# A change to a kernel

A Trainium2 kernel in raw Bass. Each change is traced through the code before it is run; then its result is given, and at the end why.

## The inputs

From the reference program:

~~~python
D_MODEL = 2048
BATCH = 1
SEQ = 256
DEPTH = 2
MIX_WIDTH = D_MODEL
MLSTM_WIDTH = MIX_WIDTH // 2
MLSTM_HEADS = 4
MLSTM_DV = MLSTM_WIDTH // MLSTM_HEADS
MLSTM_DK = MLSTM_DV // 2
MLSTM_CHUNK = 64
POOL_WIDTH = MIX_WIDTH - MLSTM_WIDTH
POOL_WINDOWS = (2, 4, 8, 16)
POOL_GROUP = POOL_WIDTH // len(POOL_WINDOWS)
EVEN_SIZES = (MLSTM_HEADS * MLSTM_DK, MLSTM_HEADS * MLSTM_DK, MLSTM_WIDTH, MLSTM_WIDTH, MLSTM_HEADS, MLSTM_HEADS, POOL_WIDTH)
EVEN_IN = sum(EVEN_SIZES)
GLA_HEADS = 4
GLA_DK_TOTAL = D_MODEL // 2
GLA_DV_TOTAL = D_MODEL
GLA_DK = GLA_DK_TOTAL // GLA_HEADS
GLA_DV = GLA_DV_TOTAL // GLA_HEADS
GLA_GATE_RANK = 16
GLA_TAU = 16.0
GLA_CHUNK = 32
ODD_SIZES = (GLA_DK_TOTAL, GLA_DK_TOTAL, GLA_DV_TOTAL, GLA_DV_TOTAL, GLA_GATE_RANK)
ODD_IN = sum(ODD_SIZES)
PEER_KEYS = 128
PEER_EXPERTS = PEER_KEYS * PEER_KEYS
PEER_HEADS = 8
PEER_QDIM = 256
PEER_HALF = PEER_QDIM // 2
PEER_TOPK = 16
PEER_BLOCK = 128
N_EVEN = (DEPTH + 1) // 2
N_ODD = DEPTH // 2
def setup_inputs(seed: int = 0) -> dict:
    key = jax.random.key(seed)
    ks = jax.random.split(key, 21)
    f32 = jnp.float32
    def nrm(k, shape, std):
        return jax.random.normal(k, shape, f32) * std
    def gain(k, shape):
        return 1.0 + 0.02 * jax.random.normal(k, shape, f32)
    return {
        'x': jax.random.normal(ks[0], (BATCH, SEQ, D_MODEL), f32),
        'e_norm': gain(ks[1], (N_EVEN, D_MODEL)),
        'e_w_in': nrm(ks[2], (N_EVEN, D_MODEL, EVEN_IN), D_MODEL ** -0.5),
        'e_b_igate': nrm(ks[3], (N_EVEN, MLSTM_HEADS), 0.1),
        'e_b_fgate': 3.0 + nrm(ks[4], (N_EVEN, MLSTM_HEADS), 0.5),
        'e_head_gain': gain(ks[5], (N_EVEN, MLSTM_WIDTH)),
        'e_w_pool': nrm(ks[6], (N_EVEN, len(POOL_WINDOWS), POOL_GROUP, POOL_GROUP), POOL_GROUP ** -0.5),
        'e_pool_scale': gain(ks[7], (N_EVEN, POOL_WIDTH)),
        'e_w_out': nrm(ks[8], (N_EVEN, MIX_WIDTH, D_MODEL), MIX_WIDTH ** -0.5),
        'o_norm': gain(ks[9], (N_ODD, D_MODEL)),
        'o_w_in': nrm(ks[10], (N_ODD, D_MODEL, ODD_IN), D_MODEL ** -0.5),
        'o_w_gate': nrm(ks[11], (N_ODD, GLA_GATE_RANK, GLA_DK_TOTAL), GLA_GATE_RANK ** -0.5),
        'o_b_gate': nrm(ks[12], (N_ODD, GLA_DK_TOTAL), 0.1),
        'o_head_gain': gain(ks[13], (N_ODD, GLA_DV_TOTAL)),
        'o_w_out': nrm(ks[14], (N_ODD, GLA_DV_TOTAL, D_MODEL), GLA_DV_TOTAL ** -0.5),
        'f_norm': gain(ks[15], (DEPTH, D_MODEL)),
        'f_w_q': nrm(ks[16], (DEPTH, D_MODEL, PEER_HEADS * PEER_QDIM), D_MODEL ** -0.5),
        'f_sub_keys': nrm(ks[17], (DEPTH, PEER_HEADS, 2, PEER_KEYS, PEER_HALF), PEER_HALF ** -0.5),
        'f_u': nrm(ks[18], (DEPTH, PEER_EXPERTS, D_MODEL), D_MODEL ** -0.5),
        'f_v': nrm(ks[19], (DEPTH, PEER_EXPERTS, D_MODEL), PEER_HEADS ** -0.5),
        'final_norm': gain(ks[20], (D_MODEL,)),
    }
def setup_inputs(seed=0):
    import zlib
    import numpy as np
    out = dict(_drawn_inputs(seed))
    spreads = {}
    factors = {'e_b_igate': 200.0, 'o_head_gain': 28.488, 'final_norm': 23.652}
    for name, (base, spread) in spreads.items():
        noise = np.random.default_rng([zlib.crc32(name.encode()), seed]).standard_normal(out[name].shape)
        drawn = base * np.exp(spread * noise) if base else spread * noise
        out[name] = jnp.asarray(drawn.astype(out[name].dtype))
    for name, factor in factors.items():
        out[name] = (out[name] * factor).astype(out[name].dtype)
    return out
~~~

## The kernel

This version passes the check below. Parts that the changes do not touch are left out, as marked.

~~~python
from contextlib import ExitStack
import concourse.bass as bass
import numpy as np
from concourse import mybir
F32 = mybir.dt.float32
F32R = mybir.dt.float32r
BF16 = mybir.dt.bfloat16
U32 = mybir.dt.uint32
ALU = mybir.AluOpType
ACT = mybir.ActivationFunctionType
AX = mybir.AxisListType
P = 128
D = 2048
T = 256
TB = T // P
KB = D // P
EPS = 1e-6
M_HEADS, M_DK, M_DV = 4, 128, 256
M_WIDTH = M_HEADS * M_DV
POOL_WINDOWS = (2, 4, 8, 16)
POOL_GROUP = 256
G_HEADS, G_DK, G_DV = 4, 256, 512
G_RANK = 16
G_TAU = 16.0
G_SUB = 16
N_KEYS = 128
HEADS = 8
TOPK = 16
ITEMS = TB * HEADS
# ... lines 30 to 36 stand in the diff
V_TURN = 8
SLAB = 1024
RING = 4
HELD = 3
NEG = -1e30
PHASES = [("qk", 0, 16), ("v", 0, 16), ("p", 0, 16), ("o", 0, 16), ("out", 0, 32), ("wq", 0, 32),
          ("u", 0, 256), ("vt", 0, 256),
          ("qk", 1, 32), ("r", 1, 32), ("v", 1, 32), ("out", 1, 32), ("wq", 1, 32),
          ("u", 1, 256), ("vt", 1, 256)]
SLAB0, _n = {}, 0
for _name, _layer, _k in PHASES:
    SLAB0[_name, _layer] = _n
    _n += _k
BLOCK0, _n = {}, 0
for _name, _layer, _k in PHASES:
    BLOCK0[_name, _layer] = _n
    if _name == "u":
        _n += DIRECT
    elif _name not in ("v", "vt", "out"):
# ... lines 56 to 68 left out
def decoder_kernel(nc, x_in, dense0, dense1, u0, u1, v_tab, keys, gains, last_gain, gates_in, w_pool, inv_count,
                   w_glow, w_gate, out):
    ctx = ExitStack()
    with ctx:
        def sb(name, shape, dt=F32):
            return ctx.enter_context(nc.sbuf_tensor(name, shape, dt))
        def S(name):
            return ctx.enter_context(nc.semaphore(name))
        spill = nc.dram_tensor("x_spill", (P, TB * D), F32).ap()
        big = sb("big", [P, 32768])
        act_hi_t = sb("act_hi_t", [P, KB, T], F32R)
        act_lo_t = sb("act_lo_t", [P, KB, T], F32R)
        ring_base = nc.sbuf_base
        w_raw = sb("w_raw", [P, RING, SLAB])
        w_lo = nc.alloc_sbuf_tensor_at("w_lo", [P, RING, SLAB], F32R, offset=ring_base)
        w_hi = sb("w_hi", [P, RING, SLAB], F32R)
        gain = sb("gain", [P, 128])
        gbias = sb("gbias", [P, 2])
        ones = sb("ones", [P, P])
        iota = sb("iota", [P, TOPK])
        iota2 = sb("iota2", [P, P, 2], BF16)
        ident = sb("ident", [P, P])
        zrow = sb("zrow", [1, P])
        epst = sb("epst", [P, 1])
        credit = sb("credit", [1, 2])
        tri01 = sb("tri01", [P, T])
# ... lines 95 to 112 stand in the diff
        s_gain = S("s_gain")
        s_consts = S("s_consts")
        s_spill = S("s_spill")
        s_reload = S("s_reload")
        s_keys = S("s_keys")
        s_out = S("s_out")
        s_hi = S("s_hi")
        s_lo = S("s_lo")
        s_used = S("s_used")
        s_evac = S("s_evac")
        s_vevac = S("s_vevac")
# ... lines 124 to 177 left out
        s_sc = S("s_sc")
        s_cvs = S("s_cvs")
        s_cexp = S("s_cexp")
        s_slots = S("s_slots")
        s_jt_ps = S("s_jt_ps")
        s_jt = S("s_jt")
        s_key1 = S("s_key1")
        s_hot1 = S("s_hot1")
        s_hot2 = S("s_hot2")
        s_hot_free = S("s_hot_free")
# ... lines 188 to 193 stand in the diff
        def at(o, n, k=None):
            a = big[:, o:o + n]
            return a if k is None else a.rearrange("p (k t) -> p k t", k=k)
        def pool_bank(j):
            return ps[:, (5, 6, 7, 2)[j // 2], T * (j % 2):T * (j % 2) + T]
        SCORES_AT, OUTPUTS_AT = (0, 1, 3, 5), (2, 4, 6, 7)
        V_BANKS = ((0, 1), (2, 7))
        O_BANK = 3
        def o_sum(h):
            return ps[:, 5 + h % 2, 0:T]
# ... lines 204 to 212 left out
        def bank(b, n=512, k=None):
            a = ps[:, b, 0:n]
            return a if k is None else a.rearrange("p (k t) -> p k t", k=k)
        def banks(b, nb):
            return ps[:, b:b + nb, :].rearrange("p b n -> p (b n)")
        G_NORM = [0, 16, 32, 48]
        G_EH, G_PS, G_OH, G_BG = 64, 72, 80, 96
# ... lines 220 to 229 left out
        def turned(j):
            b, o = j // 4 * 2, P * (j % 4)
            return ps[:, b:b + 2, o:o + P]
# ... lines 233 to 278 left out
        def _(pool):
# ... lines 280 to 318 left out
            pool.memset(credit[:, :], 0.0).then_inc(s_hot_free, 2)
            pool.wait_ge(s_hot_free, 2)
            pool.memset(credit[:, :], 0.0).then_inc(s_g, 4)
            pool.wait_ge(s_g, 4)
# ... lines 323 to 325 left out
            def whole(fill):
                for c in range(CHUNKS):
                    pool.wait_ge(s_alo, KB * fill + 2 * c + 2)
                    pool.tensor_tensor(at(HT + 512 * c, 512, 2), act_hi_t[:, 2 * c:2 * c + 2, :].bitcast(F32),
                                       act_lo_t[:, 2 * c:2 * c + 2, :].bitcast(F32), ALU.add).then_inc(s_h, 1)
# ... lines 331 to 333 left out
            pool.wait_ge(s_evac, BLOCK0["o", 0])
# ... lines 335 to 339 left out
            for g in range(4):
# ... lines 341 to 344 left out
                pool.tensor_tensor(pt, src, pt, ALU.subtract).then_inc(s_mixed, 1)
            def exponents():
# ... lines 347 to 350 left out
                pool.tensor_tensor(at(O_QE, 2048).rearrange("p (g t) -> p g t", t=G_SUB), b3,
                                   b3[:, :, mid:mid + 1].broadcast_to([P, 128, G_SUB]), ALU.subtract).then_inc(s_karg, 1)
                for g in range(T // G_SUB):
                    s0, n = g // G_PER * P, G_SUB * (g % G_PER + 1)
                    ref = G_SUB * g + mid
                    if g == 2:
                        for o, t in ((O_QX, P), (O_KX, 0)):
                            pool.tensor_tensor(at(o, 1024, 8), b8[:, :, t:t + P],
                                               b8[:, :, P - 1:P].broadcast_to([P, 8, P]), ALU.subtract).then_inc(s_karg, 1)
                    if g >= KE_BUFS:
                        pool.wait_ge(s_att_ps, att_count(g - KE_BUFS))
                    pool.tensor_tensor(ke_buf(g)[:, :, 0:n], b8[:, :, s0:s0 + n],
                                       b8[:, :, ref:ref + 1].broadcast_to([P, 8, n]), ALU.subtract).then_inc(s_karg, 1)
            for layer in range(2):
# ... lines 365 to 373 left out
                pool.memset(at(DIRECT * T, (N_KEYS - DIRECT) * T), 1.0).then_inc(s_ones, 1)
# ... lines 375 to 377 left out
                if layer == 1:
                    pool.wait_ge(s_used, SLAB0["vt", 1] + N_KEYS + RING)
# ... lines 380 to 386 left out
        def _(act):
            pending = [None]
            count = [0]
            def chain(ins):
                ins.then_inc(s_act, 1)
                count[0] += 1
                act.wait_ge(s_act, count[0])
            def hi(slot, n):
                act.wait_ge(s_landed[slot], (n // RING + 1) * 16 if isinstance(n, int) else (n - slot) * 4 + 16)
                act.activation(w_hi[:, slot, :], w_raw[:, slot, :], ACT.Copy).then_inc(s_hi, 1)
# ... lines 397 to 406 left out
            def stream(name, layer, nblocks, evac, after=None):
# ... lines 408 to 424 left out
                def last():
# ... lines 426 to 430 left out
            def block_to(name, layer, o, func=ACT.Copy, width=T, skip=0, scale=1.0, hi_part=None):
                n0 = SLAB0[name, layer]
                turnwise = [0]
                def evac(b):
                    if isinstance(b, int):
                        par = b % 2
                        dst = at(o + skip + b * width, T)
                    else:
                        par = 1 - turnwise[0] % 2
                        turnwise[0] += 1
                        dst = big[:, bass.ds(b * width + (o + skip), T)]
                    act.wait_ge(s_used, b * 2 + (n0 + 2))
                    act.activation(dst, bank(par, T), func, scale=scale).then_inc(s_evac, 1)
                return evac
            def v_groups(layer, ngroups, o, row):
                n0 = SLAB0["v", layer]
                for g in range(ngroups):
# ... lines 448 to 455 left out
                    def evac(g=g):
                        act.wait_ge(s_used, n0 + 8 * g + 8)
                        for tb in range(TB):
                            act.activation(at(o + row * tb + 512 * g, 512), bank(3 + 2 * (g % 2) + tb),
                                           ACT.Copy).then_inc(s_vevac, 1)
# ... lines 461 to 470 left out
            def deviation(k, tb):
                act.wait_ge(s_msum, TB * k + tb + 1)
                act.activation(root[:, tb:tb + 1], msum[:, tb:tb + 1], ACT.Sqrt, bias=epst[:, 0:1],
                               scale=1.0 / D).then_inc(s_root, 1)
# ... lines 475 to 481 left out
            def turned_hi(k):
                for j in range(KB):
                    if j % 4 == 0:
                        act.wait_ge(s_turned, TB * KB * k + KB + j + 4)
                    act.activation(act_hi_t[:, j, :].rearrange("p (b t) -> p b t", b=TB), turned(j), ACT.Copy,
                                   scale=gain[:, G_NORM[k] + j:G_NORM[k] + j + 1]).then_inc(s_ahi, 1)
# ... lines 488 to 505 left out
            def chunk_hi(c):
                act.activation(act_hi_t[:, 2 * c:2 * c + 2, :], at(HT + 512 * c, 512, 2), ACT.Copy).then_inc(s_ahi, 2)
            def even():
# ... lines 509 to 519 left out
                act.activation(rows(5), rows(1), ACT.Exp, scale=-1.0).then_inc(s_floor, 1)
# ... lines 521 to 530 left out
                def roots():
                    for c in range(2):
                        act.wait_ge(s_ssq_ps, c + 1)
                        act.activation(at(E_PE + 512 * c, 512), bank(3 + c), ACT.Sqrt, bias=epst[:, 0:1],
                                       scale=1.0 / M_DV).then_inc(s_hstd, 1)
                def pooled(tiles):
                    for j in tiles:
                        act.wait_ge(s_pool_ps, j // 2 * 2 + 2)
                        act.activation(at(HT + T * j, T), pool_bank(j), ACT.Copy,
                                       scale=gain[:, G_PS + j:G_PS + j + 1]).then_inc(s_pool_out, 1)
# ... lines 541 to 564 left out
            def odd():
                deviations(2)
                norm(2, SLAB0["qk", 1])
                def gl_copy():
                    act.wait_ge(s_gl_ps, 1)
                    act.activation(big[0:G_RANK, O_GLT:O_GLT + T], ps[0:G_RANK, 7, 0:T], ACT.Copy).then_inc(s_gl, 1)
                def o_root(h):
                    act.wait_ge(s_ssq_ps, 2 + h + 1)
                    act.activation(at(O_B + T * h, T), o_sum(h), ACT.Sqrt, bias=epst[:, 0:1],
                                   scale=1.0 / G_DV).then_inc(s_hstd, 1)
# ... lines 575 to 579 left out
                def k_exp(g):
                    if g == 2:
                        for o, sign in ((O_QX, 1.0), (O_KX, -1.0)):
                            act.wait_ge(s_karg, 4 if o == O_QX else 5)
                            act.activation(at(o, 1024), at(o, 1024), ACT.Exp, scale=sign / G_TAU).then_inc(s_kexp, 1)
# ... lines 585 to 587 left out
                    act.activation(ke, ke, ACT.Exp, scale=-1.0 / G_TAU).then_inc(s_kexp, 1)
                def q_exp():
                    act.wait_ge(s_karg, 1)
                    act.activation(at(O_QE, 2048), at(O_QE, 2048), ACT.Exp, scale=1.0 / G_TAU).then_inc(s_kexp, 1)
# ... lines 592 to 605 left out
                def v_evac(g):
                    act.wait_ge(s_used, SLAB0["v", 1] + 8 * g + 8)
                    for tb in range(TB):
                        act.activation(at(O_V + 2048 * tb + 512 * g, 512), bank(V_BANKS[g % 2][tb]),
                                       ACT.Copy).then_inc(s_vevac, 1)
                def o_evac(h):
                    act.wait_ge(s_o_ps, h + 1)
                    act.activation(at(O_KE + 1024 * h, 1024), banks(O_BANK, 2), ACT.Square).then_inc(s_osq, 1)
                    act.activation(at(HT + 1024 * h, 1024), banks(O_BANK, 2), ACT.Copy).then_inc(s_o, 1)
                act.wait_ge(s_evac, BLOCK0["out", 1])
# ... lines 616 to 640 left out
            def experts(layer):
# ... lines 642 to 645 left out
                def q_evac(b):
                    if isinstance(b, int):
                        par = b % 2
                    else:
                        par = 1 - q_turn[0] % 2
                        q_turn[0] += 1
                    act.wait_ge(s_used, b * 2 + (qbase + 2))
                    if not (isinstance(b, int) and b < 2 and layer == 0):
                        act.wait_ge(s_sc_ps, b + 16 * layer)
                    act.activation(at(K_QS + T * par, T), bank(par, T), ACT.Copy).then_inc(s_evac, 1)
                s_turn = [0]
                def sc_save(q):
                    if isinstance(q, int):
                        if q < 0:
                            return
                        par, head = q % 2, q // 2
                        act.wait_ge(s_sc_ps, 16 * layer + q + 2)
                        act.activation(sc[:, :, head, par, :], bank(2 + par, T, TB), ACT.Copy).then_inc(s_sc, 1)
                    else:
                        par = s_turn[0] % 2
                        s_turn[0] += 1
                        act.wait_ge(s_sc_ps, q + (16 * layer + 2))
                        src = big[:, bass.ds(q * P + K_SC, 2048 + P)]
                        dst = src.rearrange("p (a n) -> p a n", n=P)[:, 0:17:16, :]
                        act.activation(dst, bank(2 + par, T, TB), ACT.Copy).then_inc(s_sc, 1)
                stream("wq", layer, 16, q_evac, after=sc_save)
                ahead(SLAB0["u", layer])
                ubase = SLAB0["u", layer]
                def ge(b, par, first=False):
                    act.wait_ge(s_used, b * 2 + (ubase + 2))
                    dst = at(b * T, T) if isinstance(b, int) else big[:, bass.ds(b * T, T)]
                    act.activation(dst, bank(par, T), ACT.Gelu).then_inc(s_evac, 1)
                act.wait_ge(s_spill, 16 * PIECES * (layer + 1))
                ge(0, 0)
                for s in range(4):
                    hi(s, ubase + 4 + s)
                    if s % 2:
                        ge(s // 2 + 1, (s // 2 + 1) % 2)
                def u_turn(i):
                    for s in range(8):
                        hi(s % 4, i * 8 + (ubase + s))
                        if s % 2:
                            ge(i * 4 + (s // 2 - 1), (s // 2 + 1) % 2)
                with act.Fori(1, SC_FIRST - 1) as i:
                    u_turn(i)
                act.wait_ge(s_cvs, layer + 1)
                act.activation(cv[:, :, :], cv[:, :, :], ACT.Exp).then_inc(s_cexp, 1)
                u_turn(SC_FIRST - 1)
# ... lines 694 to 702 stand in the diff
                                ge(b, b % 2)
                            else:
                                inside(b, (s // 2 + 1) % 2)
                mix_turn(SC_FIRST)
                with act.Fori(SC_FIRST + 1, N_KEYS // 4) as i:
                    mix_turn(i)
                vbase = SLAB0["vt", layer]
# ... lines 710 to 717 stand in the diff
                c_hi(1, 1)
                inside(N_KEYS - 1, 1)
                hi(2, vbase + 2)
                hi(3, vbase + 3)
                def v_blocks(i, blocks):
                    for q in blocks:
                        hi(2 * q % 4, i * 2 * V_TURN + (vbase + 2 * q))
                        c_hi(i * V_TURN + q, q)
                        hi(2 * q % 4 + 1, i * 2 * V_TURN + (vbase + 2 * q + 1))
                v_blocks(0, range(2, V_TURN))
                act.wait_ge(s_mix, (N_KEYS - DIRECT) * (layer + 1))
                with act.Fori(1, N_KEYS // V_TURN - 1) as i:
                    v_blocks(i, range(V_TURN))
                i = N_KEYS // V_TURN - 1
                v_blocks(i, range(V_TURN - 4))
                for s in range(8):
                    hi(s % 4, vbase + 2 * N_KEYS - 8 + s)
                    if s < 4:
                        c_hi(N_KEYS - 4 + s, V_TURN - 4 + s)
# ... lines 737 to 743 left out
            for c in range(2):
                act.activation(at(F_OUT + D + 512 * c, 512), at(F_SCALED + 512 * c, 512), ACT.Copy,
                               scale=rroot[:, 1:2]).then_inc(s_fin_act, 1)
        @block.vector
        def _(dve):
            count = [0]
            def chain(ins):
                ins.then_inc(s_vec, 1)
                count[0] = count[0] + 1
                dve.wait_ge(s_vec, count[0])
            def lo(slot, n):
                dve.wait_ge(s_hi, n + 1)
                dve.tensor_tensor(w_lo[:, slot, :], w_raw[:, slot, :], w_hi[:, slot, :].bitcast(F32),
                                  ALU.subtract).then_inc(s_lo, 1)
            def ahead(n0):
                for s in range(RING):
                    lo(s, n0 + s)
# ... lines 761 to 771 left out
            def residual(layer):
                n0 = SLAB0["out", layer]
                for s in range(RING, 32):
                    lo(s % RING, n0 + s)
                    if s % 8 == 3:
                        g = s // 8 - 1
                        dve.wait_ge(s_used, n0 + 8 * g + 8)
                        for tb in range(TB):
                            dve.tensor_tensor(xs(tb, g), xs(tb, g), bank(OUT_BANKS[layer][g % 2][tb]),
                                              ALU.add).then_inc(s_xadd, 1)
                k = 2 * layer + 1
                for tb in range(TB):
# ... lines 784 to 787 left out
                    dve.tensor_tensor(xs(tb, 3), xs(tb, 3), bank(OUT_BANKS[layer][1][tb]), ALU.add).then_inc(s_xadd, 1)
                    deviation(k, tb)
            def deviation(k, tb):
                dve.wait_ge(s_square, 8 * k + (8 if tb else FIRST_DONE[k]))
                dve.tensor_reduce(msum[:, tb:tb + 1], ssq[:, 4 * tb:4 * tb + 4], AX.X, ALU.add).then_inc(s_msum, 1)
# ... lines 793 to 796 left out
                else:
                    chain(ins)
                    dve.tensor_scalar(diag[:, tb, :], ident[:, :], rroot[:, tb:tb + 1], None, ALU.mult).then_inc(s_diag, 1)
            def turned_lo(k, fill):
                for j in range(KB):
                    if j % 4 == 0:
                        dve.wait_ge(s_ahi, KB * fill + j + 4)
                    dve.scalar_tensor_tensor(out=act_lo_t[:, j, :].rearrange("p (b t) -> p b t", b=TB), in0=turned(j),
                                             scalar=gain[:, G_NORM[k] + j:G_NORM[k] + j + 1],
                                             in1=act_hi_t[:, j, :].bitcast(F32).rearrange("p (b t) -> p b t", b=TB),
                                             op0=ALU.mult, op1=ALU.subtract).then_inc(s_alo, 1)
# ... lines 808 to 811 left out
            def chunk_lo(fill, c):
                dve.wait_ge(s_ahi, KB * fill + 2 * c + 2)
                dve.tensor_tensor(act_lo_t[:, 2 * c:2 * c + 2, :], at(HT + 512 * c, 512, 2),
                                  act_hi_t[:, 2 * c:2 * c + 2, :].bitcast(F32), ALU.subtract).then_inc(s_alo, 2)
# ... lines 816 to 821 left out
            def even():
# ... lines 823 to 845 left out
                dve.tensor_tensor(rows(1), rows(0), rows(3), ALU.add).then_inc(s_rows, 1)
                v_groups(0, 2)
                ahead(SLAB0["p", 0])
                def masked(h):
                    dve.wait_ge(s_d_ps, h + 1)
                    dve.tensor_tensor(at(E_PE + 384 * h, 384), bank(3 + h % 2, 384), at(E_MASK, 384),
                                      ALU.add).then_inc(s_dm, 1)
                def weights(h):
# ... lines 854 to 856 left out
                    dve.scalar_tensor_tensor(out=pe_h, in0=bank(5 + h % 2, 384), scalar=M_DK ** -0.5, in1=pe_h,
                                             op0=ALU.mult, op1=ALU.mult).then_inc(s_s, 1)
                def output(h):
# ... lines 860 to 865 left out
                    dve.tensor_tensor(at(HT + 2048 + 512 * h, 512, 2), bank(7, 512, 2),
                                      stdv[:, :].unsqueeze(1).broadcast_to([P, 2, T]), ALU.mult).then_inc(s_hn, 1)
# ... lines 868 to 879 left out
                def gated(h):
                    dve.wait_ge(s_evac, BLOCK0["o", 0] + 2 * h + 2)
                    y = at(HT + 2048 + 512 * h, 512)
                    dve.tensor_tensor(y, y, at(E_SO + 512 * h, 512), ALU.mult).then_inc(s_y, 1)
# ... lines 884 to 902 left out
            def odd():
# ... lines 904 to 911 left out
                def magnitude():
                    biased(1)
                    dve.wait_ge(s_bias, 2)
                    dve.scalar_tensor_tensor(out=at(O_KE + 2048, 2048), in0=at(O_KE, 2048), scalar=-1.0,
                                             in1=at(O_KE, 2048), op0=ALU.mult, op1=ALU.max).then_inc(s_la, 1)
# ... lines 917 to 926 left out
                def q_mul():
                    dve.wait_ge(s_evac, BLOCK0["qk", 1] + 8)
                    dve.wait_ge(s_kexp, 1)
                    dve.scalar_tensor_tensor(out=at(O_QE, 2048), in0=at(O_QE, 2048), scalar=G_DK ** -0.5,
                                             in1=at(O_Q, 2048), op0=ALU.mult, op1=ALU.mult).then_inc(s_ke, 1)
                def k_mul(g):
                    if g == 2:
                        dve.wait_ge(s_kexp, 4)
                        dve.scalar_tensor_tensor(out=at(O_QX, 1024, 8), in0=at(O_QX, 1024, 8), scalar=G_DK ** -0.5,
                                                 in1=at(O_Q, 2048, 8)[:, :, P:T], op0=ALU.mult,
                                                 op1=ALU.mult).then_inc(s_ke, 1)
                        dve.wait_ge(s_kexp, 5)
                        dve.tensor_tensor(at(O_KX, 1024, 8), at(O_KX, 1024, 8), at(O_K, 2048, 8)[:, :, 0:P],
                                          ALU.mult).then_inc(s_ke, 1)
                    s0, n = g // G_PER * P, G_SUB * (g % G_PER + 1)
                    dve.wait_ge(s_evac, BLOCK0["r", 1])
                    dve.wait_ge(s_kexp, exp_count(g))
                    ke = ke_buf(g)[:, :, 0:n]
                    dve.tensor_tensor(ke, ke, at(O_K, 2048, 8)[:, :, s0:s0 + n], ALU.mult).then_inc(s_ke, 1)
                def causal():
                    dve.wait_ge(s_att_ps, T // G_SUB + 1)
                    for hp in range(2):
                        dve.tensor_tensor(at(O_ATT + 512 * hp, 512, 2), bank(3 + hp, 512, 2),
                                          tri01[:, :].unsqueeze(1).broadcast_to([P, 2, T]), ALU.mult).then_inc(s_att, 1)
                        dve.tensor_tensor(at(O_ATT + 1024 + 512 * hp, 512, 2)[:, :, P:T],
                                          bank(5 + hp, 512, 2)[:, :, P:T],
                                          tri01[:, 0:P].unsqueeze(1).broadcast_to([P, 2, P]), ALU.mult).then_inc(s_att, 1)
# ... lines 954 to 964 left out
                def head(h, half):
# ... lines 966 to 970 left out
                    for c in (2 * h + half,):
# ... lines 972 to 976 left out
                        dve.tensor_tensor(at(HT + 512 * c, 512), at(HT + 512 * c, 512), at(O_R + 512 * c, 512),
                                          ALU.mult).then_inc(s_y, 1)
# ... lines 979 to 1011 left out
            def topk_steps(i):
# ... lines 1013 to 1036 left out
                yield lambda: tk_chain(dve.tensor_tensor(
                    pick.rearrange("p (c k j) -> p c k j", c=2, j=TOPK),
                    pick.rearrange("p (c k j) -> p c k j", c=2, j=TOPK),
                    sif.rearrange("p (c j) -> p c j", c=2).unsqueeze(2).broadcast_to([P, 2, TOPK, TOPK]), ALU.mult))
                if isinstance(i, int):
                    de, dc = e12[:, :, i, :], cv[:, i, :]
                else:
                    de = e12[:, :, bass.ds(i, 1), :].rearrange("p c a k -> p c (a k)")
                    dc = cv[:, bass.ds(i, 1), :].rearrange("p a k -> p (a k)")
                yield lambda: tk_chain(dve.tensor_reduce(de, pick.rearrange("p (c k j) -> p c k j", c=2, j=TOPK), AX.X, ALU.add))
                yield lambda: tk_chain(dve.tensor_copy(dc, tv))
            def experts(layer):
                norm(2 * layer + 1, FILL["k", layer], SLAB0["wq", layer])
                ubase = SLAB0["u", layer]
                def topk_turn(item, n0, slabs):
# ... lines 1052 to 1055 left out
                    for s in slabs:
                        lo(s % 4, n0 + s)
# ... lines 1058 to 1061 left out
                with dve.Fori(1, 6) as i:
                    for s in range(RING):
                        lo(s, i * RING + (qbase + s))
                dve.wait_ge(s_sc, 16 * layer + 3)
                topk_turn(0, qbase + 24, range(8))
                ahead(ubase)
                dve.wait_ge(s_sc, 16 * (layer + 1) + 1)
                topk_turn(1, ubase, range(4, 8))
                with dve.Fori(1, ITEMS - 1) as i:
                    topk_turn(i + 1, i * 8 + ubase, range(8))
                chain(dve.tensor_copy(csum[:, :], cv[:, :, 0:1].rearrange("p i k -> p (i k)")))
                dve.tensor_tensor(cv[:, :, :], cv[:, :, :], csum[:, :].unsqueeze(2).broadcast_to([P, ITEMS, TOPK]),
                                  ALU.subtract).then_inc(s_cvs, 1)
                lo(0, ubase + 8 * (SC_FIRST - 1))
                lo(1, ubase + 8 * (SC_FIRST - 1) + 1)
                dve.wait_ge(s_cexp, layer + 1)
                chain(dve.tensor_reduce(csum[:, :], cv[:, :, :], AX.X, ALU.add))
# ... lines 1079 to 1141 stand in the diff
                    dve.wait_ge(s_chi, m + 1)
# ... lines 1143 to 1156 stand in the diff
                    for q in blocks:
                        lo(2 * q % 4, i * 2 * V_TURN + (vbase + 2 * q))
                        c_lo(i * V_TURN + q, i * V_TURN + (m0 + q), q)
                        lo(2 * q % 4 + 1, i * 2 * V_TURN + (vbase + 2 * q + 1))
                v_blocks(0, range(2, V_TURN))
                with dve.Fori(1, N_KEYS // V_TURN - 1) as i:
                    v_blocks(i, range(V_TURN))
                v_blocks(N_KEYS // V_TURN - 1, range(V_TURN - 4))
                for s in range(8):
                    lo(s % 4, vbase + 2 * N_KEYS - 8 + s)
                    if s < 4:
                        c_lo(N_KEYS - 4 + s, m0 + N_KEYS - 4 + s, V_TURN - 4 + s)
                dve.wait_ge(s_reload, 16 * PIECES * (layer + 1))
                k = 2 * layer + 2
                def add(n):
                    tb, c = BY_BANK[n]
                    if c < 2:
                        dve.wait_ge(s_used, vbase + 2 * N_KEYS - RING)
                    elif n < 7:
                        dve.wait_ge(s_ypart, 4 * layer + 1 + (n - 4) + 1)
                    else:
                        dve.wait_ge(s_used, vbase + 2 * N_KEYS)
                    dve.tensor_tensor(xs(tb, c), xs(tb, c), bank(2 * c + tb),
                                      ALU.add).then_inc(s_xadd, 1)
                for n in range(4):
                    add(n)
                if layer == 1:
                    dve.wait_ge(s_last_gain, 16)
                    dve.wait_ge(s_xadd, rows_added(k, 4))
                    for c in range(2):
                        dve.tensor_tensor(at(F_SCALED + 512 * c, 512), xs(1, c), at(F_GAIN + 512 * c, 512),
                                          ALU.mult).then_inc(s_scaled, 1)
                for n in range(4, 6):
                    add(n)
                deviation(k, 0)
                def finished(tb, c):
                    dve.scalar_tensor_tensor(out=at(F_OUT + D * tb + 512 * c, 512), in0=xs(tb, c),
                                             scalar=rroot[:, tb:tb + 1], in1=at(F_GAIN + 512 * c, 512),
                                             op0=ALU.mult, op1=ALU.mult).then_inc(s_fin, 1)
# ... lines 1196 to 1214 left out
        def _(pe):
# ... lines 1216 to 1229 left out
            def gemm(name, layer, nblocks, fill=None, between=None, strict=False):
                n0, b0 = SLAB0[name, layer], BLOCK0[name, layer]
                def blk(i, par, first=False):
                    if first and strict:
                        pe.wait_ge(s_evac, b0)
                    elif not (isinstance(i, int) and b0 + 2 * i + par < 2):
                        pe.wait_ge(s_evac, i * 2 + (b0 + par - 1))
# ... lines 1237 to 1306 left out
            def even():
# ... lines 1308 to 1319 left out
                def scores(h):
                    if h == 0:
                        pe.wait_ge(s_rows, 1)
                        pe.wait_ge(s_vevac, 4)
                        pe.wait_ge(s_evac, BLOCK0["p", 0])
# ... lines 1325 to 1337 left out
                def outputs(h):
# ... lines 1339 to 1351 left out
                    pe.matmul(ps[:, 2, T:2 * T], sel[:, h, 0:P], rows(5), start=True, stop=True).then_inc(s_num_ps, 1)
# ... lines 1353 to 1369 left out
                def blocks(name, beside):
                    b0, n0 = BLOCK0[name, 0], SLAB0[name, 0]
                    for b in range(8):
                        pe.wait_ge(s_evac, b0 + b - 1)
# ... lines 1374 to 1383 left out
            def odd():
                def low():
# ... lines 1386 to 1424 left out
                for b in range(KB):
                    pe.wait_ge(s_evac, BLOCK0["qk", 1] + b - 1)
# ... lines 1427 to 1431 left out
                for b in range(KB):
                    pe.wait_ge(s_evac, BLOCK0["r", 1] + b - 1)
# ... lines 1434 to 1459 left out
                pe.wait_ge(s_evac, BLOCK0["out", 1])
# ... lines 1461 to 1482 left out
            def experts(layer):
                pe.wait_ge(s_keys, 16 * (layer + 1))
                def key_scores(q, par=None):
                    par = q % 2 if par is None else par
                    pe.wait_ge(s_evac, q + (BLOCK0["wq", layer] + 1))
                    if not (isinstance(q, int) and q < 2):
                        pe.wait_ge(s_sc, q + 16 * layer)
                    rhs = at(K_KEYS + P * q, P) if isinstance(q, int) else big[:, bass.ds(q * P + K_KEYS, P)]
                    for tb in range(TB):
                        ins = pe.matmul(ps[:, 2 + par, P * tb:P * (tb + 1)], at(K_QS + T * par + P * tb, P), rhs,
# ... lines 1493 to 1495 left out
                ub, u0_ = BLOCK0["u", layer], SLAB0["u", layer]
                def u_turn(i, after=None):
                    for b in range(4):
                        pe.wait_ge(s_evac, i * 4 + (ub + b - 1))
# ... lines 1500 to 1504 left out
                def scatter_turn(i):
                    for b in range(4):
                        if isinstance(i, int) and b < 2:
                            pe.wait_ge(s_evac, ub + DIRECT + b - 1)
                        else:
                            pe.wait_ge(s_mix, i * 4 + ((N_KEYS - DIRECT) * layer + b - 1))
                        for half in range(2):
                            s = 2 * b + half
                            scatter(i, s)
                            half_block(s % 4, i * 8 + (u0_ + 8 * SC_FIRST + s), b % 2, half)
                def slots(s):
                    if s != 3:
                        return
                    pe.wait_ge(s_slots, layer + 1)
                    for c in range(2):
                        for tb in range(TB):
                            pe.transpose(ps[:, 3, T * c + P * tb:T * c + P * (tb + 1)],
                                         e12[:, c, HEADS * tb:HEADS * (tb + 1), :].rearrange("p h k -> p (h k)"),
                                         ident[:, :])
                    for tb in range(TB):
                        ins = pe.transpose(ps[:, 4, P * tb:P * (tb + 1)],
                                           cv[:, HEADS * tb:HEADS * (tb + 1), :].rearrange("p h k -> p (h k)"),
                                           ident[:, :])
# ... lines 1528 to 1542 stand in the diff
                u_turn(SC_FIRST - 1, slots)
                scatter_turn(0)
                with pe.Fori(1, SC_TURNS) as i:
                    scatter_turn(i)
                v0, m0 = SLAB0["vt", layer], N_KEYS * layer
                def v_piece(s, half, buf, tb, n, first=False):
                    t, c = slice(P * tb, P * (tb + 1)), slice(512 * n, 512 * (n + 1))
                    o = bank(4 * half + 2 * n + tb)
                    pe.matmul(o, act_lo_t[:, buf, t], w_hi[:, s % 4, c], start=first, stop=False, skip_group_check=True)
                    pe.matmul(o, act_hi_t[:, buf, t], w_lo[:, s % 4, c], start=False, stop=False, skip_group_check=True)
                    return pe.matmul(o, act_hi_t[:, buf, t], w_hi[:, s % 4, c], start=False, stop=False,
                                     skip_group_check=True)
                def v_blocks(i, blocks):
                    for q in blocks:
                        pe.wait_ge(s_clo, i * V_TURN + (m0 + q + 1))
                        first = isinstance(i, int) and i == 0 and q == 0
                        for half in range(2):
                            s = 2 * q + half
                            pe.wait_ge(s_lo, i * 2 * V_TURN + (v0 + s + 1))
                            if first and half:
                                pe.wait_ge(s_g, SC_TURNS * 4 * (layer + 1) + 4)
                            for n in (1, 0):
                                for tb in range(TB):
                                    if first and not half and n == 0:
                                        pe.wait_ge(s_mix, (N_KEYS - DIRECT) * (layer + 1) - 1 + tb)
# ... lines 1568 to 1570 left out
                with pe.Fori(1, N_KEYS // V_TURN - 1) as i:
                    v_blocks(i, range(V_TURN))
                v_blocks(N_KEYS // V_TURN - 1, range(V_TURN - 4))
                for s in range(8 - HELD):
                    if s < 4:
                        pe.wait_ge(s_clo, m0 + N_KEYS - 4 + s + 1)
                    pe.wait_ge(s_lo, v0 + 2 * N_KEYS - 8 + s + 1)
# ... lines 1578 to 1581 left out
                for tb in range(TB):
                    for n in range(2):
                        for s in range(8 - HELD, 8):
                            if tb == 0 and n == 0:
                                pe.wait_ge(s_lo, v0 + 2 * N_KEYS - 8 + s + 1)
# ... lines 1587 to 1648 left out
~~~

## The check

Each version is built for the chip and then run in the instruction-level simulator with its race detector on. The run must end, and the outputs must be finite and agree with the reference within bounds. A version can fail by a data race, a semaphore race, a deadlock, NaN or inf, wrong values, a read of memory that it has not written, or a refusal by the build. The simulator fills memory that was never written with NaN and refuses most reads of bytes that still belong to an earlier tile.

## Change 1, to the kernel above

~~~diff
--- before.py
+++ after.py
@@ -30,7 +30,7 @@
 DIRECT = N_KEYS // 2
 SC_TOKENS = 16
 SC_TURNS = T // SC_TOKENS
-WPARTS = 3
+WPARTS = 2
 PIECES = 8
 PIECE = KB * T // PIECES
 SC_FIRST = DIRECT // 4
@@ -95,18 +95,20 @@
         stdv_base = nc.sbuf_base
         stdv = sb("stdv", [P, T])
         diag = stdv[:, :].rearrange("p (b t) -> p b t", b=TB)
+        rstd = sb("rstd", [P, T])
+        e12 = sb("e12", [P, 2, ITEMS, TOPK])
+        cv = sb("cv", [P, ITEMS, TOPK])
+        csum = sb("csum", [P, ITEMS])
+        sb("hot_room", [P, 1008])
         key1 = nc.alloc_sbuf_tensor_at("key1", [P, 2, P, 2], BF16, offset=stdv_base)
-        rstd = sb("rstd", [P, T])
+        hot2 = nc.alloc_sbuf_tensor_at("hot2", [P, 2, 2, P], F32R, offset=stdv_base + 1024)
+        hot1 = nc.alloc_sbuf_tensor_at("hot1", [P, 2, 2, WPARTS, P], F32R, offset=stdv_base + 3072)
+        whole_w = nc.alloc_sbuf_tensor_at("whole_w", [P, 4, P], F32, offset=stdv_base + 7168)
+        assert nc.sbuf_base == stdv_base + 9216
         small = sb("small", [P, 16])
         ssq, msum, root, rroot = small[:, 0:8], small[:, 8:10], small[:, 10:12], small[:, 12:14]
-        e12_base = nc.sbuf_base
-        e12 = sb("e12", [P, 2, ITEMS, TOPK])
-        cv = sb("cv", [P, ITEMS, TOPK])
-        hot1 = nc.alloc_sbuf_tensor_at("hot1", [P, 2, WPARTS, P, 2], BF16, offset=e12_base)
-        hot2 = sb("hot2", [P, 2, P, 2], BF16)
-        csum = sb("csum", [P, ITEMS])
         jt = sb("jt", [P, 2, T], BF16)
-        jw = sb("jw", [P, T // 2, WPARTS, 2], BF16)
+        jw = sb("jw", [P, WPARTS, T], F32R)
         ps = ctx.enter_context(nc.psum_tensor("ps", [P, 8, 512], F32))
         s_x = [S(f"s_x{c}") for c in range(4)]
         s_landed = [S(f"s_landed{s}") for s in range(RING)]
@@ -188,6 +190,8 @@
         s_ones = S("s_ones")
         s_gelu = S("s_gelu")
         s_mix = S("s_mix")
+        s_part = S("s_part")
+        s_sum = S("s_sum")
         s_g = S("s_g")
         s_chi = S("s_chi")
         s_clo = S("s_clo")
@@ -694,9 +698,26 @@
                 def inside(b, par):
                     act.wait_ge(s_used, b * 2 + (ubase + 2))
                     act.activation(bank(par, T), bank(par, T), ACT.Gelu).then_inc(s_gelu, 1)
+                def weighted(i, s):
+                    act.wait_ge(s_key1, i * 8 + (8 * (SC_TURNS * layer - SC_FIRST) + s + 1))
+                    t0, b = i * SC_TOKENS + (2 * s - SC_FIRST * SC_TOKENS), s % 2
+                    for x in range(2):
+                        for c in range(WPARTS):
+                            w = jw[:, c, t0 + x:t0 + x + 1] if isinstance(i, int) else jw[:, c, bass.ds(t0 + x, 1)]
+                            ins = act.activation(hot1[:, b, x, c, :], key1[:, b, :, x], ACT.Copy, scale=w.bitcast(F32))
+                    ins.then_inc(s_hot1, 1)
+                def halves(n, k):
+                    act.wait_ge(s_hot_free, n * 2 + (SC_TURNS * 8 * layer + 2))
+                    act.wait_ge(s_g, n + (SC_TURNS * 4 * layer + 3))
+                    low = ps[:, 4 + 2 * (k % 2):6 + 2 * (k % 2), :].rearrange("p b (x c e) -> p (b x) c e", x=2, c=WPARTS)
+                    act.activation(whole_w[:, :, :], low[:, :, 1, :], ACT.Copy).then_inc(s_part, 1)
                 def mix_turn(i):
                     for s in range(8):
                         hi(s % 4, i * 8 + (ubase + s))
+                        n = i * 4 + (s // 2 - 1 - 4 * SC_FIRST)
+                        if s % 2 == 0 and not (isinstance(n, int) and n < 1):
+                            halves(n, (s // 2 - 2) % 4)
+                        weighted(i, s)
                         if s % 2:
                             b = i * 4 + (s // 2 - 1)
                             if isinstance(b, int) and b < DIRECT:
@@ -710,8 +731,11 @@
                 def c_hi(block_, buf):
                     src = at(block_ * T, T) if isinstance(block_, int) else big[:, bass.ds(block_ * T, T)]
                     act.activation(act_hi_t[:, buf, :], src, ACT.Copy).then_inc(s_chi, 1)
+                last = SC_TURNS * 4
                 hi(0, vbase)
+                halves(last - 1, 2)
                 hi(1, vbase + 1)
+                halves(last, 3)
                 act.wait_ge(s_g, SC_TURNS * 4 * (layer + 1) + 4)
                 act.wait_ge(s_used, vbase - 1)
                 c_hi(0, 0)
@@ -1079,63 +1103,66 @@
                 chain(dve.reciprocal(csum[:, :], csum[:, :]))
                 dve.tensor_tensor(cv[:, :, :], cv[:, :, :], csum[:, :].unsqueeze(2).broadcast_to([P, ITEMS, TOPK]),
                                   ALU.mult).then_inc(s_slots, 1)
-                for s in range(2, 8):
+                for s in range(2, 6):
                     lo(s % 4, ubase + 8 * (SC_FIRST - 1) + s)
                 dve.wait_ge(s_jt_ps, layer + 1)
                 dve.tensor_copy(jt[:, :, :].rearrange("p c t -> p (c t)"), bank(3))
                 chain(dve.tensor_copy(rstd[:, :], bank(4, T)))
-                pairs = rstd[:, :].rearrange("p (t x) -> p t x", x=2)
-                for c in range(WPARTS):
-                    chain(dve.tensor_copy(jw[:, :, c, :], pairs))
-                    if c < WPARTS - 1:
-                        chain(dve.tensor_tensor(pairs, pairs, jw[:, :, c, :], ALU.subtract))
+                chain(dve.tensor_copy(jw[:, 0, :], rstd[:, :]))
+                chain(dve.tensor_tensor(jw[:, 1, :], rstd[:, :], jw[:, 0, :].bitcast(F32), ALU.subtract))
                 done = SC_TURNS * layer
-                mixed0, spread0 = (N_KEYS - DIRECT) * layer, SC_TURNS * 4 * layer + 4
-                def spread(i, k, mixed):
-                    if not (isinstance(mixed, int) and mixed == mixed0):
-                        dve.wait_ge(s_mix, mixed)
-                    dve.wait_ge(s_hot_free, i * 8 + (done * 8 + 2 * (k + 1) + 2))
+                mixed0, spread0 = (N_KEYS - DIRECT) * layer, SC_TURNS * 4 * layer
+                def gathered(n, k):
+                    dve.wait_ge(s_part, n + spread0)
+                    halves = ps[:, 4 + 2 * (k % 2):6 + 2 * (k % 2), :].rearrange("p b (x c e) -> p (b x) c e", x=2, c=WPARTS)
+                    dve.tensor_tensor(whole_w[:, :, :], halves[:, :, 0, :], whole_w[:, :, :], ALU.add).then_inc(s_sum, 1)
+                def spread(n, mixed):
+                    if not (isinstance(mixed, int) and mixed == 0):
+                        dve.wait_ge(s_mix, mixed + mixed0)
+                    dve.wait_ge(s_sum, n + spread0)
                     grid = at(0, N_KEYS * T).rearrange("p (e t) -> p e t", t=T)
-                    t0 = i * SC_TOKENS + 4 * k
-                    dst = grid[:, :, t0:t0 + 4] if isinstance(i, int) else grid[:, :, bass.ds(t0, 4)]
-                    dve.tensor_tensor(dst, dst, bank(4 + k).rearrange("p (t e) -> p e t", t=4),
-                                      ALU.mult).then_inc(s_g, 1)
+                    t0 = n * 4 - 4
+                    dst = grid[:, :, t0:t0 + 4] if isinstance(n, int) else grid[:, :, bass.ds(t0, 4)]
+                    dve.tensor_tensor(dst, dst, whole_w[:, :, :].rearrange("p t e -> p e t"), ALU.mult).then_inc(s_g, 1)
                 def one_hots(i, s):
                     dve.wait_ge(s_hot_free, i * 8 + (done * 8 + s + 1))
-                    t0, p0, b = i * SC_TOKENS + 2 * s, i * (SC_TOKENS // 2) + s, s % 2
+                    t0, b = i * SC_TOKENS + 2 * s, s % 2
                     num = jt[:, :, t0:t0 + 2] if isinstance(i, int) else jt[:, :, bass.ds(t0, 2)]
-                    w = jw[:, p0:p0 + 1, :, :] if isinstance(i, int) else jw[:, bass.ds(p0, 1), :, :]
-                    w = w.rearrange("p a c x -> p (a c) x")
                     dve.tensor_tensor(key1[:, b, :, :], iota2[:, :, :], num[:, 0, :].unsqueeze(1).broadcast_to([P, P, 2]),
                                       ALU.is_equal).then_inc(s_key1, 1)
-                    dve.tensor_tensor(hot2[:, b, :, :], iota2[:, :, :], num[:, 1, :].unsqueeze(1).broadcast_to([P, P, 2]),
-                                      ALU.is_equal).then_inc(s_hot2, 1)
-                    dve.wait_ge(s_key1, i * 8 + (done * 8 + s + 1))
-                    dve.tensor_tensor(hot1[:, b, :, :, :],
-                                      key1[:, b, :, :].unsqueeze(1).broadcast_to([P, WPARTS, P, 2]),
-                                      w.unsqueeze(2).broadcast_to([P, WPARTS, P, 2]), ALU.mult).then_inc(s_hot1, 1)
-                def mix(b, par, spreads):
-                    dve.wait_ge(s_g, spreads)
-                    dve.wait_ge(s_gelu, b + ((N_KEYS - DIRECT) * layer - DIRECT + 1))
+                    dve.tensor_tensor(hot2[:, b, :, :], iota2[:, :, 0].unsqueeze(1).broadcast_to([P, 2, P]),
+                                      num[:, 1, :].unsqueeze(2).broadcast_to([P, 2, P]), ALU.is_equal).then_inc(s_hot2, 1)
+                def mix(n, par):
+                    dve.wait_ge(s_g, n + (spread0 + 3))
+                    dve.wait_ge(s_gelu, n + mixed0)
+                    b = n + (DIRECT - 1)
                     dst = at(b * T, T) if isinstance(b, int) else big[:, bass.ds(b * T, T)]
                     dve.tensor_tensor(dst, dst, bank(par, T), ALU.mult).then_inc(s_mix, 1)
                 def scatter_turn(i):
                     for s in range(8):
-                        if s % 2:
-                            b = i * 4 + (SC_FIRST * 4 + (s - 5) // 2)
-                            if not (isinstance(b, int) and b < DIRECT):
-                                mix(b, (s - 5) // 2 % 2, i * 4 + (spread0 - 2 + (s + 1) // 2))
+                        n = i * 4 + (s // 2 - 1)
+                        pair = not (isinstance(n, int) and n < 1)
+                        if isinstance(n, int) and n == 1 and s % 2:
+                            dve.wait_ge(s_evac, BLOCK0["u", layer] + DIRECT)
+                            dve.wait_ge(s_ones, layer + 1)
+                        if s % 2 and pair:
+                            mix(n, s // 2 % 2)
                         lo(s % 4, i * 8 + (ubase + 8 * SC_FIRST + s))
-                        if s in (4, 6):
-                            spread(i, (s - 4) // 2, i * 4 + (mixed0 - 2 + s // 2))
-                        elif s in (0, 2) and not isinstance(i, int):
-                            spread(i - 1, s // 2 + 2, i * 4 + (mixed0 - 2 + s // 2))
-                        one_hots(i, s)
-                dve.wait_ge(s_evac, BLOCK0["u", layer] + DIRECT)
-                dve.wait_ge(s_ones, layer + 1)
+                        if s % 2 == 0 and pair:
+                            gathered(n, (s // 2 - 2) % 4)
+                        if s % 2 and pair:
+                            spread(n, n)
+                        if s < 7:
+                            one_hots(i, s + 1)
+                        elif not (isinstance(i, int) and i == SC_TURNS - 1):
+                            one_hots(i + 1, 0)
+                one_hots(0, 0)
+                for s in range(6, 8):
+                    lo(s % 4, ubase + 8 * (SC_FIRST - 1) + s)
                 scatter_turn(0)
-                with dve.Fori(1, SC_TURNS) as i:
+                with dve.Fori(1, SC_TURNS - 1) as i:
                     scatter_turn(i)
+                scatter_turn(SC_TURNS - 1)
                 vbase = SLAB0["vt", layer]
                 m0 = N_KEYS * layer
                 def c_lo(block_, m, buf):
@@ -1143,14 +1170,17 @@
                     src = at(block_ * T, T) if isinstance(block_, int) else big[:, bass.ds(block_ * T, T)]
                     dve.tensor_tensor(act_lo_t[:, buf, :], src, act_hi_t[:, buf, :].bitcast(F32),
                                       ALU.subtract).then_inc(s_clo, 1)
-                mix(N_KEYS - 2, 0, spread0 + SC_TURNS * 4 - 2)
+                last = SC_TURNS * 4
+                mix(last - 1, 0)
                 lo(0, vbase)
-                spread(SC_TURNS - 1, 2, mixed0 + N_KEYS - DIRECT - 1)
+                gathered(last - 1, 2)
+                spread(last - 1, last - 1)
                 lo(1, vbase + 1)
-                spread(SC_TURNS - 1, 3, mixed0 + N_KEYS - DIRECT - 1)
+                gathered(last, 3)
+                spread(last, last - 1)
                 c_lo(0, m0, 0)
                 c_lo(1, m0 + 1, 1)
-                mix(N_KEYS - 1, 1, spread0 + SC_TURNS * 4)
+                mix(last, 1)
                 lo(2, vbase + 2)
                 lo(3, vbase + 3)
                 def v_blocks(i, blocks):
@@ -1528,15 +1558,13 @@
                     ins.then_inc(s_jt_ps, 1)
                 def scatter(i, s):
                     done = SC_TURNS * layer
-                    if s % 2 == 0:
-                        pe.wait_ge(s_g, i * 4 + (done * 4 + s // 2 + 1))
+                    if s % 2 == 0 and not (isinstance(i, int) and layer == 0 and 4 * i + s // 2 < 2):
+                        pe.wait_ge(s_sum, i * 4 + (done * 4 + s // 2 - 1))
                     pe.wait_ge(s_hot2, i * 8 + (done * 8 + s + 1))
                     pe.wait_ge(s_hot1, i * 8 + (done * 8 + s + 1))
                     for x in range(2):
-                        t = 2 * (s % 2) + x
-                        for c in range(WPARTS):
-                            ins = pe.matmul(ps[:, 4 + s // 2, P * t:P * (t + 1)], hot2[:, s % 2, :, x],
-                                            hot1[:, s % 2, c, :, x], start=c == 0, stop=c == WPARTS - 1)
+                        ins = pe.matmul(ps[:, 4 + s % 4, T * x:T * (x + 1)], hot2[:, s % 2, x, :],
+                                        hot1[:, s % 2, x, :, :].rearrange("p c e -> p (c e)"), start=True, stop=True)
                     ins.then_inc(s_hot_free, 1)
                 with pe.Fori(0, SC_FIRST - 1) as i:
                     u_turn(i)
~~~

### Trace

1. Hunks in order.
 - `WPARTS` goes 3 to 2.
 - Allocation: `rstd`, `e12`, `cv`, `csum`, `hot_room` follow `stdv`. `key1`, `hot2`, `hot1` (now F32R) and the new `whole_w` are aliases from `stdv_base`. `jw` becomes `[P, 2, T]` F32R.
 - Semaphores `s_part` and `s_sum` are added.
 - ACT gains `weighted` (writes `hot1`) and `halves` (banks 4..7 to `whole_w`), with two `halves` calls in the tail.
 - DVE: `gathered`, `spread`, `one_hots`, `mix` and the turn order are rewritten, `lo` for s=6,7 moves later, and the last turn is peeled.
 - DVE tail: the last pairs are re-counted.
 - PE `scatter`: one matmul per token, bank `4 + s % 4`, waiting on `s_sum`.

2. Alias bytes. The plain tensors take 1024+1024+2048+1024+64+4032 = 9216, so the assert holds. `key1` takes 0..1024, `hot2` 1024..3072, `hot1` 3072..7168 and `whole_w` 7168..9216, with no overlap among the four.

3. Total space. `big` 131072 plus four 16384 tensors (`w_lo` is an alias) gives 196608. `gain` through `tri01` add 3668, the block 9216, `small` 64, `jt` 1024 and `jw` 2048: 212628. The Trainium skill's SBUF page gives about 208 KiB usable, 212992. Rounding the three tiny tensors to 32 bytes adds 76. It fits narrowly.

4. Do the aliases destroy live data? `hot2` covers `rstd` and half of `e12`; `hot1` covers the rest of `e12`, `cv` and `csum`. DVE passes `dve.wait_ge(s_jt_ps, layer + 1)` after PE transposed `e12` and `cv`, and the chained `jw` ops finish reading `rstd` before `one_hots(0, 0)`. ACT writes `hot1` only after `s_key1`. Closed.

5. Operands. `hot2` and `hot1` are written as F32R, and both sides of the matmul are F32R. `key1` holds 0 or 1 and each `jw` part is already F32R, so each product is exact. The rhs is 256 wide, and two `start=True` matmuls fill separate halves of a bank; the second clears bits, not data, and nothing accumulates. `gathered` has one PSUM input. `spread` has two SBUF inputs starting at partition 0. The scale is a `[P, 1]` F32 view. Two parts give about the precision of the hi/lo split already used for weights.

6. Layout. Slot s holds tokens 2s and 2s+1 in bank 4+s%4. `p (b x) c e` over two banks gives four tokens with parts c. Pair n (from 1) has slots 2n-2 and 2n-1, banks 4,5 for odd n and 6,7 for even n. `halves(1, 0)` falls at turn 0 s=4, `(2, 1)` at s=6, `(3, 2)` at the next s=0, `(4, 3)` at s=2. All match, and `t0 = n * 4 - 4` matches too.

7. Buffer reuse. `one_hots` for global slot g waits `s_hot_free` ≥ g+1 with a start of 2, so scatters up to g-2 are complete. That frees `hot2`; PE waited for `s_hot1`, so ACT's `key1` reads are also over, and `hot1` is free before `weighted(g)`. `halves(n)` waits for 2n+2, both slots of the pair, and for `s_g` ≥ n+3, spread n-1 complete, so `whole_w` is free.

8. PSUM reuse. Zero-based pair p overwrites pair p-2, which is n = p-1; `scatter` waits `s_sum` ≥ p-1. `gathered` follows `s_part`, so both readers are finished. For p=0, bank 4 was read by the copy to `rstd`, ordered by `s_hot2`. Layer 1 adds 64 to the `s_sum` and `s_part` counts.

9. Deadlock at the start? DVE does lo 122..125, then waits `s_jt_ps`; PE's `slots` acts at s=3 of that turn, slab 123, which has its lo. `one_hots(0,0)` needs a count of 1. Then lo 126,127 and turn 0:
 - s=0: lo 128, one-hot 1. s=1: lo 129, one-hot 2, needing scatter 0. s=2: lo 130, one-hot 3, needing scatter 1 after slab 128.
 - ACT s=1 does `ge(63)`, s=3 `inside(64)` after slab 129, s=4 `halves(1)` after scatter 1.
 - DVE s=4: lo 132, `gathered(1)`, one-hot 5, needing scatter 3 after slab 130. s=5: evac and ones waits, `mix(1)`, lo 133, `spread(1)`, one-hot 6, needing scatter 4.
 - PE before scatter 4 needs mix 1 and sum 1, both issued already.
 - ACT s=6 `halves(2)` needs spread 1, issued. DVE s=7 `mix(2)` needs `inside(65)` from ACT s=5.
 No cycle appears.

10. Middle trip i=5. DVE s=0: `gathered(19)` needs `halves(19)`, thus scatters 36,37 and spread 18, both from turn 4. PE slot 40 (p=20) needs sum 19. PE b=0 needs mix 19, DVE s=1, which needs gelu 19, block 82, issued by ACT at s=7 of its previous turn. These advance.

11. Were removed waits needed? The `s_evac` and `s_ones` waits used to precede turn 0. Now they stand at n=1, odd s, before the first `mix` and `spread`; earlier ops of that turn do not touch the grid. The pool's own waits before the memset are left out and unchanged.

12. Grid read-modify-write. `spread(n)` waits for mix n; `mix(n)` waits `s_g` ≥ n+3, only spread n-1. In the loop that suffices. In the tail, does `mix(64)` follow `spread(64)` in block 127 with only spread 63 awaited? Between them stand `c_lo(0)` and `c_lo(1)`, which wait on `s_chi`; `c_hi` comes after ACT's wait `s_g` ≥ 64·(layer+1)+4, which is spread 64. Completion is therefore ordered.

13. Tail counts. Turn 15 ends at n=62; 63 and 64 follow. ACT's `halves(63)` and `halves(64)` stand before its wait for all spreads, and DVE's matching `gathered` calls need nothing later. `inside(127)` follows `c_hi(1, 1)`, and DVE's `mix(64)` follows `c_lo(1)`. Each layer adds 64 to `s_mix`, `s_sum`, `s_part`, `s_g`, and 128 to `s_key1` and `s_hot_free`. The second half of the v phase waits for every spread before banks 4..7 are rewritten.

14. Weighing. No fault follows from the printed lines. The riskiest access is the tail `mix(64)` over block 127, closed by the `s_chi` wait; next are the narrow space total and the register-indexed scale operand, about which the Trainium skill states no prohibition. The forecast is a pass.

Verdict before the run: it passes the check (chance of passing: 79 in 100).

### Result

The version passed the check. It also gave the right result on a Trainium2 chip.

## Why change 1 passed

A near version deadlocked:

~~~text
DeadlockException: Deadlock detected!
simulate(): machine quiescent with 52 timeline(s) still parked — deadlock:
  core 0 I-1256: parked on SemWait { wait: SyncWait { sync_type: semaphore, id: 179, ant_name: Some("s_key1"), wait_mode: sem_ge_imm, wait_value: Some(2), wait_reg: None }, receive_overhead_ns: 8 }
  core 0 I-14968: parked on SemWait { wait: SyncWait { sync_type: semaphore, id: 116, ant_name: Some("s_used"), wait_mode: sem_ge_reg, wait_value: None, wait_reg: Some("SP_tmp_118") }, receive_overhead_ns: 0 }
[cut]
~~~

From that version to this one:

~~~diff
--- before.py
+++ after.py
@@ -1143,4 +1143,7 @@
                         n = i * 4 + (s // 2 - 1)
                         pair = not (isinstance(n, int) and n < 1)
+                        if isinstance(n, int) and n == 1 and s % 2:
+                            dve.wait_ge(s_evac, BLOCK0["u", layer] + DIRECT)
+                            dve.wait_ge(s_ones, layer + 1)
                         if s % 2 and pair:
                             mix(n, s // 2 % 2)
@@ -1157,6 +1160,4 @@
                 for s in range(6, 8):
                     lo(s % 4, ubase + 8 * (SC_FIRST - 1) + s)
-                dve.wait_ge(s_evac, BLOCK0["u", layer] + DIRECT)
-                dve.wait_ge(s_ones, layer + 1)
                 scatter_turn(0)
                 with dve.Fori(1, SC_TURNS - 1) as i:
~~~

The easiest break is at the start of `scatter_turn(0)`. In `mix_turn(SC_FIRST)`, ACT now issues `weighted(i, s)` ahead of the block activation in each odd slot. At s = 1 it waits for `s_key1` ≥ 16·8 + (8·(0 − 16) + 1 + 1) = 2 in layer 0, and only then issues `ge(63)`, the last increment toward `s_evac` ≥ `BLOCK0["u", layer] + DIRECT`. The second `s_key1` increment comes from `one_hots(0, 1)`, which DVE issues at s = 0 inside `scatter_turn(0)`.

The near version waited for that `s_evac` count before `scatter_turn(0)`. DVE therefore needed `ge(63)`, while ACT needed a one-hot behind DVE's wait. The message fits: I-1256 is parked on `s_key1` with value 2, likely ACT's `weighted`. The `s_used` wait is likely the weight stream stalled behind it. DVE's own entry is cut.

Here the guard `n == 1 and s % 2` puts both waits at s = 5, after `one_hots(0, 1)` to `one_hots(0, 5)` and still before the first `mix` and `spread` touch the grid. In the kernel before the change the early waits were harmless because ACT had no `weighted` before `ge(63)`. The rule, that an in-order queue must not wait for work behind a signal it issues later, comes from the code and the message.

The trace in hindsight. The forecast was right. Step 9 decided it: it issues one-hot 1 at DVE s = 0, places the "evac and ones waits" at s = 5, and finds no cycle. It does not name ACT's wait of `s_key1` ≥ 2 ahead of `ge(63)`, so the exact cycle that the move avoids goes unstated. Step 11 justified the move only by what touches the grid. Step 11 leaves the Pool's waits before the memset to unprinted lines, and step 3's total assumes no further allocation in unprinted lines. The result settles the doubts about space and the register-indexed scale.

To carry over. When a change makes one engine wait for a second engine's new signal before work that the second already awaits, check that the second engine issues that signal before its own wait; a wait can move down to the first access it protects.
